# A change to a kernel

A Trainium2 kernel in Tile. Each change is traced through the code before it is run; then its result is given, and at the end why.

## The inputs

From the reference program:

~~~python
D_MODEL = 1024
BATCH = 1
SEQ = 512
DEPTH = 2
D_FF = 2816
PLE_DIM = 256
CONV_WIDTH = 3
CONV_CH = 512
S5_CH = 512
S5_GROUP = 16
S5_GROUPS = S5_CH // S5_GROUP
S5_STATE = 64
AB_IN = 3 * CONV_CH + S5_CH
N_HEADS = 8
HEAD_DIM = 128
N_KV_HEADS = 2
IDX_HEADS = 8
IDX_DIM = 64
TOPK_MAX = 256
Q_BLOCK = 128
C_SIZES = (N_HEADS * HEAD_DIM, N_KV_HEADS * HEAD_DIM, N_KV_HEADS * HEAD_DIM,
           IDX_HEADS * IDX_DIM, IDX_DIM, IDX_HEADS)
C_SPLITS = tuple(int(v) for v in np.cumsum(C_SIZES)[:-1])
C_IN = int(sum(C_SIZES))
ROPE_THETA = 500000.0
ROT_FRAC = 4
LN_EPS = 1e-5
DN_ALPHA = (2 * DEPTH) ** 0.25
DN_BETA = (8 * DEPTH) ** -0.25
N_EVEN = (DEPTH + 1) // 2
N_ODD = DEPTH // 2
kernel_name = 'hybrid_conv_s5_dsa_macaron_deepnorm'
~~~

The reference program's inputs, by name, type and shape:

~~~text
x: float32 [1, 512, 1024]
p: float32 [2, 1, 512, 256]
positions: int32 [1, 512]
ln_g: float32 [2, 3, 1024]
ln_b: float32 [2, 3, 1024]
ffn_w1: float32 [2, 2, 1024, 2816]
ffn_w3: float32 [2, 2, 1024, 2816]
ffn_w2: float32 [2, 2, 2816, 1024]
ple_w_proj: float32 [2, 256, 1024]
ple_w_gate: float32 [2, 1024, 1024]
ab_w_in: float32 [1, 1024, 2048]
ab_w_out: float32 [1, 1024, 1024]
conv_w: float32 [1, 3, 512]
s5_lam_re: float32 [1, 32, 64]
s5_lam_im: float32 [1, 32, 64]
s5_log_dt: float32 [1, 32]
s5_b_re: float32 [1, 32, 64, 16]
s5_b_im: float32 [1, 32, 64, 16]
s5_c_re: float32 [1, 32, 16, 64]
s5_c_im: float32 [1, 32, 16, 64]
s5_d: float32 [1, 512]
s5_w_glu: float32 [1, 512, 512]
s5_b_glu: float32 [1, 512]
c_w_in: float32 [1, 1024, 2120]
c_w_out: float32 [1, 1024, 1024]
~~~

## The kernel

This version passes the check below. Parts that the changes do not touch are left out, as marked.

~~~python
import math
from contextlib import ExitStack
import numpy as np
import concourse.bass as bass
import concourse.tile as tile
from concourse import mybir
from concourse._compat import with_exitstack
F = mybir.dt.float32
R = mybir.dt.float32r
I32 = mybir.dt.int32
AF = mybir.ActivationFunctionType
OP = mybir.AluOpType
P = 128
T = 512
HALF = T // 2
D = 1024
KD = D // P
FF = 2816
NF = FF // P
ALPHA = math.sqrt(2.0)
EPS = 1e-5
CHUNKS = ((0, 8), (8, 16), (16, 22))
TAIL = 4
WIDE = 1024
ROUND = 12582912.0
NEG = -3.0e38
TAKEN = -3.39e38
FAR = -1.0e30
TOPK = 128
WI_SCALE = 8 ** -0.5 * 64 ** -0.5
QK_SCALE = P ** -0.5
def short_parts(x, n):
    out = []
    for _ in range(n):
        m, e = math.frexp(x)
        part = math.ldexp(math.floor(m * 256), e - 8)
        out.append(part)
        x -= part
    return out + [float(np.float32(x))]
PI_PARTS = short_parts(math.pi, 4)
class Stream:
    LOAD, SPLIT = 6, 4
    def __init__(self, nc, ctx, tc, pieces):
        self.nc, self.pieces, self.n = nc, pieces, len(pieces)
        self.raw_pool = ctx.enter_context(tc.tile_pool(name="wraw", bufs=3))
        self.pool = ctx.enter_context(tc.tile_pool(name="wsplit", bufs=5))
        self.raw, self.got = {}, {}
        self.loaded = self.split = self.used = self.freed = 0
        self.lo_engine = nc.vector
    def _load(self):
        i = self.loaded
        t = self.raw[i] = self.raw_pool.tile([P, WIDE], F, name="wraw", tag="wraw")
        self.nc.sync.dma_start(t, self.pieces[i])
        self.loaded += 1
    def parts(self):
        return [self.pool.tile([P, WIDE], R, name=f"w{s}", tag=f"w{s}") for s in ("hi", "lo")]
    def cut(self, t, hi, lo):
        self.nc.scalar.copy(hi, t)
        self.lo_engine.tensor_sub(lo, t, hi.bitcast(F))
    def _split(self):
        i = self.split
        while self.loaded <= i:
            self._load()
        self.got[i] = self.parts()
        self.cut(self.raw.pop(i), *self.got[i])
        self.split += 1
    def half(self, i, h, split):
        c = slice(h * WIDE // 2, (h + 1) * WIDE // 2)
        if not split:
            if h == 0:
                self.raw[i] = self.raw_pool.tile([P, WIDE], F, name="wraw", tag="wraw")
                self.loaded += 1
            self.nc.sync.dma_start(self.raw[i][:, c], self.pieces[i][:, c])
            return
        if h == 0:
            self.got[i] = self.parts()
            self.split += 1
        self.cut(self.raw[i][:, c], *(x[:, c] for x in self.got[i]))
    def ahead(self):
        while self.loaded < min(self.n, self.freed + self.LOAD):
            self._load()
        while self.split < min(self.n, self.freed + self.SPLIT):
            self._split()
    def take(self):
        i = self.used
        while self.split <= i:
            self._split()
        self.used += 1
        return self.got.pop(i)
    def free(self, n=1):
        for _ in range(n):
            self.freed += 1
            self.ahead()
class Norm:
    def __init__(self, p, ln, h):
        self.p, self.ln, self.h = p, ln, h
        self.fwd, self.off = {}, {}
        self.st = p.work.tile([P, 2, 2, 6], F, name="lnst")
    def fwd_bank(self, q, c):
        if (q, c) not in self.fwd:
            self.fwd[q, c] = self.p.bank("L" if q == 0 else "D" if self.h and c else "U")
        return self.fwd[q, c]
    def transposes(self, js, qs=(0, 1)):
        p = self.p
        for q in qs:
            for j in js:
                t0 = self.h * HALF + q * P
                b = self.fwd_bank(q, j // 4)
                p.nc.tensor.transpose(b[:, (j % 4) * P:(j % 4 + 1) * P], p.u[:, j, t0:t0 + P], p.ident)
    def stats(self, c, qs=(0, 1)):
        for q in qs:
            self.p.nc.vector.bn_stats(self.st[:, q, c, :], self.fwd_bank(q, c))
    def variance(self):
        p, v = self.p, self.p.nc.vector
        self.mv = p.work.tile([P, 2, 2], F, name="lnmv")
        for q in range(2):
            v.bn_aggr(self.mv[:, q, :], self.st[:, q])
    def rstd(self):
        p, v, mv = self.p, self.p.nc.vector, self.mv
        n, y, z, m = (p.work.tile([P, 2], F, name=f"ln{s}") for s in "nyzm")
        v.tensor_scalar(n, mv[:, :, 1], EPS, None, op0=OP.add)
        v.tensor_scalar(y.bitcast(I32), n.bitcast(I32), 1, None, op0=OP.logical_shift_right)
        v.tensor_scalar(y.bitcast(I32), y.bitcast(I32), -1.0, float(0x5F3759DF), op0=OP.mult, op1=OP.add)
        v.tensor_scalar(n, n, -0.5, None, op0=OP.mult)
        for _ in range(3):
            for q in range(2):
                v.scalar_tensor_tensor(z[:, q:q + 1], y[:, q:q + 1], n[:, q:q + 1], y[:, q:q + 1],
                                       op0=OP.mult, op1=OP.mult)
            for q in range(2):
                v.scalar_tensor_tensor(y[:, q:q + 1], z[:, q:q + 1], 1.5, y[:, q:q + 1],
                                       op0=OP.add, op1=OP.mult)
        v.scalar_tensor_tensor(m, mv[:, :, 0], -1.0, y, op0=OP.mult, op1=OP.mult)
        self.ym = y, m
    def rows(self):
        p = self.p
        self.sc = [p.bank("U" if self.h == 0 else "L")[:, :HALF] for _ in range(2)]
        for i in (1, 0):
            for q in range(2):
                p.nc.tensor.transpose(self.sc[i][:, q * P:(q + 1) * P],
                                      self.ym[i][:, q:q + 1].to_broadcast([P, P]), p.ident)
    def part(self, jp):
        p = self.p
        js = slice(2 * jp, 2 * jp + 2)
        cols = slice(self.h * HALF, (self.h + 1) * HALF)
        return [x[:, js, cols] for x in (p.u, *p.x)]
    def offset(self, jp):
        p = self.p
        if jp % 2 == 0:
            t = p.work.tile([P, 2, T], F, name="lnt", tag="t4").rearrange("p s (q t) -> p s q t", q=2)
            self.off[jp], self.off[jp + 1] = t[:, 0], t[:, 1]
        for s in range(2):
            gam, bet = (p.lnw[:, self.ln, i, 2 * jp + s:2 * jp + s + 1] for i in range(2))
            p.nc.scalar.activation(self.off[jp][:, s], self.sc[1], AF.Identity, bias=bet, scale=gam)
    def scale(self, jp):
        p, v = self.p, self.p.nc.vector
        u = self.part(jp)[0]
        for s in range(2):
            gam = p.lnw[:, self.ln, 0, 2 * jp + s:2 * jp + s + 1]
            v.scalar_tensor_tensor(u[:, s], u[:, s], gam, self.sc[0], op0=OP.mult, op1=OP.mult)
    def out(self, jp):
        p = self.p
        u, hi, _ = self.part(jp)
        p.nc.vector.tensor_add(u, u, self.off.pop(jp))
        p.nc.scalar.copy(hi, u)
    def low(self, jp, engine=None):
        u, hi, lo = self.part(jp)
        (engine or self.p.nc.vector).tensor_sub(lo, u, hi.bitcast(F))
    def step(self, i):
        if i == 0:
            if self.h == 0:
                self.transposes((6, 7))
                self.stats(1)
            else:
                self.transposes((6, 7), (0,))
                self.transposes((4, 5, 6, 7), (1,))
                self.stats(1)
            self.variance()
        elif i == 3 + self.h:
            self.rows()
    def after(self, i):
        p, pool = self.p, self.p.nc.gpsimd
        if i == 0:
            if self.h:
                self.first.low(2)
            self.rstd()
            if self.h:
                self.first.low(3)
        i -= self.h
        if i == 3:
            self.offset(0)
            self.offset(1)
            self.scale(0)
            self.scale(1)
            self.out(0)
            if self.h:
                self.out(1)
            self.offset(2)
            self.low(0, None if self.h else pool)
        elif i == 4:
            self.offset(3)
            self.scale(2)
            if self.h == 0:
                self.out(1)
            else:
                self.low(1, pool)
        elif i == 5:
            if self.h == 0:
                self.low(1)
            self.scale(3)
            self.out(2)
            self.out(3)
        elif i == 6 and self.h:
            self.low(2)
            self.low(3)
class Program:
    def __init__(self, ctx, tc, a):
# ... lines 217 to 219 left out
        self.keep = ctx.enter_context(tc.tile_pool(name="keep", bufs=1))
        self.work = ctx.enter_context(tc.tile_pool(name="work", bufs=2))
        self.psum = ctx.enter_context(tc.tile_pool(name="psum", bufs=1, space=bass.MemoryType.PSUM))
        self.dram = ctx.enter_context(tc.tile_pool(name="dram", bufs=1, space=bass.MemoryType.DRAM))
        self.pairs = ctx.enter_context(tc.tile_pool(name="pairs", bufs=2))
        wts = a["wts"]
        pieces = [wts[i] for i in range(wts.shape[0])]
        self.ws = Stream(nc, ctx, tc, pieces)
        self.u = self.keep.tile([P, KD, T], F, name="u")
        self.ident = self.keep.tile([P, P], F, name="ident")
        self.lnw = self.keep.tile([P, 6, 2, KD], F, name="lnw")
        self.bgs = None
        self.pending = None
    def bank(self, tag):
        return self.psum.tile([P, T], F, name=tag, tag=tag, bufs={"U": 4, "D": 2, "L": 2}[tag])
    def pair(self):
        return tuple(self.pairs.tile([P, KD, T], R, name=f"x{s}", tag=f"x{s}") for s in "hl")
    def bg(self, n=1):
        for _ in range(n):
            if self.bgs is not None and next(self.bgs, self) is self:
                self.bgs = None
    def bg_all(self):
        while self.bgs is not None:
            self.bg()
    def mm(self, out, w, x, ks, xs, cols, first=True, last=True):
        (wh, wl), (xh, xl) = w, x
        n = len(ks)
        for i, (k, xk) in enumerate(zip(ks, xs)):
            s = slice(k * P, (k + 1) * P)
            for j, (p, q) in enumerate(((wh, xh), (wh, xl), (wl, xh))):
                self.nc.tensor.matmul(out, lhsT=p[:, s], rhs=q[:, xk, cols],
                                      start=first and i == 0 and j == 0,
                                      stop=last and i == n - 1 and j == 2)
    def token_major(self, out, w, n, t):
        per = KD // len(w)
        for k in range(KD):
            c = slice((k % per) * n, (k % per + 1) * n)
            xh, xl = (x[:, k, t * P:(t + 1) * P] for x in self.x)
            wh, wl = (x[:, c] for x in w[k // per])
            for j, (x, y) in enumerate(((xh, wh), (xh, wl), (xl, wh))):
                self.nc.tensor.matmul(out, lhsT=x, rhs=y, start=k == 0 and j == 0, stop=k == KD - 1 and j == 2)
    def whole(self):
        w = self.ws.take()
        b = self.bank("U")
        self.mm(b, w, self.x, range(KD), range(KD), slice(0, T))
        self.ws.free()
        return b
    def group(self, done):
        ws = self.ws
        w = [ws.take() for _ in range(4)]
        p = [self.bank("U") for _ in range(4)]
        for h in range(2):
            cols = slice(h * HALF, (h + 1) * HALF)
            step = 0
            for k0 in range(0, KD, 4):
                for m in range(0, 4, 2):
                    for k in range(k0, k0 + 4):
                        for q in (m, m + 1):
                            self.mm(p[q][:, cols], w[q], self.x, [k], [k], cols, k == 0, k == KD - 1)
                        if h == 0 and k % 2:
                            self.pending.step(step)
                            self.pending.after(step)
                            step += 1
                    if h and k0:
                        done(m, p[m:m + 2])
                        ws.free(2)
            ws.lo_engine = self.nc.vector
            ws.SPLIT = 4
    def group_whole(self, done):
        ws = self.ws
        w = [ws.take() for _ in range(4)]
        p = [self.bank("U") for _ in range(4)]
        for k in range(KD):
            for q in range(4):
                self.mm(p[q], w[q], self.x, [k], [k], slice(0, T), k == 0, k == KD - 1)
        ws.SPLIT = 4
        for m in range(0, 4, 2):
            done(m, p[m:m + 2])
            ws.free(2)
    def split_pair(self, pair, j, src, lo=None):
        nc = self.nc
        hi, low = pair
        nc.scalar.copy(hi[:, j, :], src)
        (lo or nc.gpsimd).tensor_sub(low[:, j, :], src, hi[:, j, :].bitcast(F))
    def begin(self):
        nc, ws = self.nc, self.ws
        self.x = self.pair()
        io = self.work.tile([P, P], I32, name="io", tag="t4")
        nc.gpsimd.iota(io, pattern=[[1, P]], base=0, channel_multiplier=-1)
        nc.vector.tensor_scalar(self.ident, io, 0.0, None, op0=OP.is_equal)
        b = self.bank("D")
        for _ in range(9):
            nc.tensor.matmul(b[:, :P], lhsT=self.ident, rhs=self.ident, start=True, stop=True)
        order = [(0, 0), 0, 1, 2, (0, 1), 3, 4, 5, (1, 0), (1, 1), 6, 7]
        for i in order:
            if isinstance(i, tuple):
                ws.half(*i, False)
            else:
                nc.sync.dma_start(self.u[:, i, :], self.a["x"][:, i, :])
        nc.scalar.dma_start(self.lnw, self.a["lnw"])
        for i in order:
            if isinstance(i, tuple):
                ws.half(*i, True)
            else:
                self.split_pair(self.x, i, self.u[:, i, :], nc.vector)
        ws.raw.clear()
        ws.ahead()
    def first_two(self, cut):
        ws = self.ws
        w = [ws.take() for _ in range(2)]
        b = [self.bank("U") for _ in range(2)]
        for k0, k1 in ((0, cut), (cut, KD)):
            for i in range(2):
                self.mm(b[i], w[i], self.x, range(k0, k1), range(k0, k1), slice(0, T), k0 == 0, k1 == KD)
        ws.free(2)
        return b
    def gate(self, pa, pb, g, i):
        nc = self.nc
        t = self.work.tile([P, 2, T], F, name="gt", tag="t4")
        nc.scalar.activation(t[:, 0], pa, AF.Silu)
        nc.vector.scalar_tensor_tensor(t[:, 1], t[:, 0], 0.5, pb, op0=OP.mult, op1=OP.mult)
        self.split_pair(g, i, t[:, 1])
    def ffn(self, ln, bg=0):
        ws = self.ws
        for c, (f0, f1) in enumerate(CHUNKS):
            g = self.pair()
            f = f0
            if c == 0 and ln:
                run = self.group if self.pending else self.group_whole
                run(lambda m, b: self.gate(b[0], b[1], g, m // 2))
                self.pending = None
                f += 2
            while f < f1:
                if f == 0 and ln == 0:
                    pa, pb = self.first_two(6)
                else:
                    pa = self.whole()
                    self.bg(bg)
                    pb = self.whole()
                self.bg(bg)
                self.gate(pa, pb, g, f - f0)
                f += 1
            n = f1 - f0
            if c < len(CHUNKS) - 1:
                for j in range(KD):
                    self.down(ws.take(), 0, g, range(n), j, c == 0)
                    ws.free()
                    self.bg(bg)
            else:
                self.bg_all()
                n -= TAIL
                per = KD // n
                for j in range(KD):
                    if j % per == 0:
                        w = ws.take()
                    self.down(w, (j % per) * n, g, range(n), j, False)
                    if j % per == per - 1:
                        ws.free()
                self.tail(g, n, ln)
    def down(self, w, k0, g, fs, j, first):
        d = self.bank("D")
        self.mm(d, w, g, range(k0, k0 + len(fs)), fs, slice(0, T))
        self.add_u(self.u[:, j, :], d, first)
    def add_u(self, u, d, first):
        if first:
            self.nc.vector.scalar_tensor_tensor(u, u, ALPHA, d, op0=OP.mult, op1=OP.add)
        else:
            self.nc.vector.tensor_add(u, u, d)
    def tail(self, g, g0, ln):
        ws, u = self.ws, self.u
        w = [ws.take() for _ in range(4)]
        ws.lo_engine = self.nc.gpsimd
        ws.SPLIT = 5
        ws.ahead()
        lns = [Norm(self, ln, h) for h in range(2)]
        lns[1].first = lns[0]
        for h in range(2):
            cols = slice(h * HALF, (h + 1) * HALF)
            if h == 1:
                self.x = self.pair()
            for jp in range(4):
                d = self.bank("D")
                for s in range(2):
                    o = d[:, s * HALF:(s + 1) * HALF]
                    self.mm(o, w[jp], g, range(s * TAIL, (s + 1) * TAIL), range(g0, g0 + TAIL), cols)
                    if h == 1:
                        lns[0].step(2 * jp + s)
                        if jp + s == 0:
                            lns[0].after(0)
                uu = u[:, 2 * jp:2 * jp + 2, cols]
                self.add_u(uu, d.rearrange("p (s t) -> p s t", s=2), False)
                if h == 0 and jp:
                    lns[0].transposes((2 * jp - 2, 2 * jp - 1))
                    if jp == 2:
                        lns[0].stats(0)
                elif jp >= 2:
                    if jp == 2:
                        lns[1].transposes(range(4))
                        lns[1].stats(0)
                    else:
                        lns[1].transposes((4, 5), (0,))
                if h == 1:
                    if jp:
                        lns[0].after(jp + 2)
                    ws.free()
        self.pending = lns[1]
    def exp_of(self, pool, out, x, shape):
        v = self.nc.vector
        n, r, e = (pool.tile(shape, F, name=f"ex{s}", tag=f"e{s}") for s in "nre")
        c = pool.tile(shape, F, name="exc", tag="ec")
# ... lines 430 to 446 left out
    def sin_cos(self, pool, sin, cos, x, shape):
        v = self.nc.vector
        n, r, q, s = (pool.tile(shape, F, name=f"sc{s}", tag=f"e{s}") for s in "nrec")
        src = x
# ... lines 451 to 482 left out
    def cmul(self, pool, out, a, b, shape, tag):
        v = self.nc.vector
        t = pool.tile(shape, F, name="cm", tag=tag)
# ... lines 486 to 490 left out
        t = pool.tile(shape, F, name="cm", tag=tag)
# ... lines 492 to 496 left out
    def s5_setup(self, es):
        nc, a = self.nc, self.a
        v = nc.vector
        pool = es.enter_context(self.tc.tile_pool(name="s5set", bufs=1))
        S = [P, 16]
        big = [pool.tile([P, 4096], F, name=f"big{i}", tag=f"big{i}") for i in range(2)]
        prm = pool.tile([P, 3, 16], F, name="prm")
        bc = pool.tile([P, 4, 16, 16], F, name="bc")
# ... lines 505 to 507 left out
        t = {k: pool.tile(S, F, name=f"s5{k}") for k in
# ... lines 509 to 535 left out
        self.s5r = self.keep.tile(S, F, name="s5r")
# ... lines 537 to 541 left out
        e = [[pool.tile(S, F, name=f"e{i}{s}") for s in "ri"] for i in range(2)]
        def square(out, x):
            v.tensor_mul(out[0], x[0], x[0])
            v.tensor_mul(t["x"], x[1], x[1])
            v.tensor_sub(out[0], out[0], t["x"])
            v.scalar_tensor_tensor(out[1], x[0], 2.0, x[1], op0=OP.mult, op1=OP.mult)
# ... lines 548 to 576 left out
        packs = self.s5d = [self.dram.tile([P, 3584], F, name=f"s5d{i}") for i in range(4)]
# ... lines 578 to 582 left out
        C = [P, 16, 16]
        ca = [x[:, :, None].to_broadcast(C) for x in (t["ar"], t["ai"])]
        cf = [x[:, :, None].to_broadcast(C) for x in (t["fr"], t["fi"])]
        bb = [[pool.tile(C, F, name=f"bb{i}{s}") for s in "ri"] for i in range(2)]
        b0 = [pool.tile([P, 16, 32], F, name=f"b0{s}") for s in "ri"]
# ... lines 588 to 591 left out
        yield
        def diagonal(dst, src, sign=None):
            for half in range(2):
                rows = slice(64 * half, 64 * half + 64)
                o = dst[rows, :, 16 * half:16 * half + 16]
                if sign is None:
                    v.tensor_copy(o, src[rows])
                else:
                    v.tensor_scalar(o, src[rows], sign, None, op0=OP.mult)
# ... lines 601 to 611 left out
        SB = big[0].rearrange("p (f r q s) -> p f r q s", f=4, r=2, q=4)
# ... lines 613 to 622 left out
        CB = big[1].rearrange("p (r i t c) -> p r i t c", r=2, i=16, t=4)
        nc.gpsimd.memset(big[1], 0.0)
        cc = [[pool.tile(C, F, name=f"bb{i}{s}") for s in "ri"] for i in range(2)]
        c0 = [pool.tile([P, 16, 32], F, name=f"c0{s}") for s in "ri"]
# ... lines 627 to 645 left out
        KB = big[0][:, :2048].rearrange("p (f q s) -> p f q s", f=4, q=4)
        nc.gpsimd.memset(KB, 0.0)
        skip = pool.tile([P, 16], F, name="skip")
# ... lines 649 to 675 left out
    def mixer_ab(self, ln):
        nc, ws, a = self.nc, self.ws, self.a
        v = nc.vector
        es = ExitStack()
        pool = es.enter_context(self.tc.tile_pool(name="ab", bufs=1))
        small = pool.tile([P, 16], F, name="small")
        nc.gpsimd.dma_start(small, a["abs"])
        bglu, cw = small[:, 0:4], small[:, 4:16].rearrange("p (c j) -> p c j", j=3)
        ut = [pool.tile([P, 4, P], F, name=f"ut{f}") for f in range(4)]
        us, z = {}, {}
        Y = self.pair()
        packs = {}
        def load(f):
            packs[f] = pool.tile([P, 3584], F, name="pack", tag="pack", bufs=2)
            nc.sync.dma_start(packs[f], self.s5d[f])
        load(0)
        load(1)
        def have_u(m, b):
            for i in range(2):
                us[m + i] = pool.tile([P, 4, P], F, name="us", tag="uz", bufs=4)
                nc.scalar.copy(us[m + i], b[i].rearrange("p (k t) -> p t k", t=4))
            if m == 0:
                along(0)
        def along(f):
            x = us.pop(f)
            turn_steps(lambda q, t: (ut[f][32 * t:32 * t + 32, q, :], x[32 * q:32 * q + 32, t, :]))
        def turn_steps(pair):
            for q in range(4):
                for t in range(4):
                    (nc.scalar.copy if t % 2 else nc.vector.tensor_copy)(*pair(q, t))
        self.group(have_u)
        self.pending = None
        hz = {}
        def states(f):
            pk = packs[f]
            SB = pk[:, 1024:2048].rearrange("p (r q s) -> p r q s", r=2, q=4)
            b = [self.bank("D") for _ in range(2)]
            uu = ut[f]
            for r in range(2):
                for q in range(4):
                    nc.tensor.matmul(b[r][:, q * P:(q + 1) * P], lhsT=SB[:, r, q, :], rhs=uu[:, q, :],
                                     start=True, stop=True)
            c, s = pk[:, 0:512], pk[:, 512:1024]
            t1 = self.work.tile([P, 2, T], F, name="m1", tag="t4")
            t2 = self.work.tile([P, 2, T], F, name="m2", tag="t4")
            zz = pool.tile([P, 2, T], F, name="zz")
            v.tensor_mul(t1[:, 0], b[0], c)
            v.tensor_mul(t1[:, 1], b[1], s)
            nc.gpsimd.tensor_add(zz[:, 0], t1[:, 0], t1[:, 1])
            v.tensor_mul(t2[:, 0], b[1], c)
            v.tensor_mul(t2[:, 1], b[0], s)
            nc.gpsimd.tensor_sub(zz[:, 1], t2[:, 0], t2[:, 1])
            for r in range(2):
                for q in range(4):
                    x = zz[:, r, q * P:(q + 1) * P]
                    v.tensor_tensor_scan(x, self.s5r[:, 4 * f + q:4 * f + q + 1].to_broadcast([P, P]), x, 0.0,
                                         op0=OP.mult, op1=OP.add)
            h = pool.tile([P, 2, 4, P + 2], F, name="hz", tag="hz", bufs=2)
            hz[f] = h
            nc.gpsimd.memset(h[:, :, :, 0:1], 0.0)
            t1 = self.work.tile([P, 2, T], F, name="m1", tag="t4")
            t2 = self.work.tile([P, 2, T], F, name="m2", tag="t4")
            v.tensor_mul(t1[:, 0], zz[:, 0], c)
            nc.gpsimd.tensor_mul(t1[:, 1], zz[:, 1], s)
            nc.gpsimd.tensor_mul(t2[:, 0], zz[:, 0], s)
            v.tensor_mul(t2[:, 1], zz[:, 1], c)
            t1, t2 = (t.rearrange("p r (q k) -> p r q k", q=4) for t in (t1, t2))
            v.tensor_sub(h[:, 0, :, 1:P + 1], t1[:, 0], t1[:, 1])
            nc.gpsimd.tensor_add(h[:, 1, :, 1:P + 1], t2[:, 0], t2[:, 1])
        def output(f):
            pk = packs.pop(f)
            CB = pk[:, 2048:3072].rearrange("p (r q s) -> p r q s", r=2, q=4)
            KB = pk[:, 3072:3584].rearrange("p (q s) -> p q s", q=4)
            b = self.bank("L")
            h = hz.pop(f)
            for q in range(4):
                o = b[:, q * P:(q + 1) * P]
                nc.tensor.matmul(o, lhsT=KB[:, q], rhs=ut[f][:, q], start=True, stop=False)
                for r in range(2):
                    nc.tensor.matmul(o, lhsT=CB[:, r, q], rhs=h[:, r, q, 0:P], start=False, stop=r == 1)
            y = self.work.tile([P, 4, P], F, name="y", tag="t4")
            nc.scalar.activation(y.rearrange("p q k -> p (q k)"), b, AF.Gelu_apprx_tanh)
            z[f] = pool.tile([P, T], F, name="z", tag="uz", bufs=4)
            zf = z[f].rearrange("p (k t) -> p t k", t=4)
            turn_steps(lambda q, t: (zf[32 * q:32 * q + 32, t, :], y[32 * t:32 * t + 32, q, :]))
            self.split_pair(Y, 4 + f, z[f])
            if f + 2 < 4:
                load(f + 2)
        conv = {}
        def hc(ct):
            b = self.whole()
            conv[ct] = pool.tile([P, T], F, name="hc")
            nc.scalar.copy(conv[ct], b)
        def gc(ct):
            b = self.whole()
            uu = pool.tile([P, T + 2], F, name="uu")
            vv = pool.tile([P, T], F, name="vv")
            nc.gpsimd.memset(uu[:, 0:2], 0.0)
            v.tensor_mul(uu[:, 2:], conv[ct], b)
            conv[ct] = vv
            v.tensor_scalar(vv, uu[:, 0:T], cw[:, ct, 0:1], None, op0=OP.mult)
            for j in (1, 2):
                v.scalar_tensor_tensor(vv, uu[:, j:j + T], cw[:, ct, j:j + 1], vv, op0=OP.mult, op1=OP.add)
        def gb(ct):
            b = self.whole()
            vv = conv.pop(ct)
            v.tensor_mul(vv, vv, b)
            self.split_pair(Y, ct, vv)
        plan = [(hc, 0), (along, 1), (states, 0), (along, 2), (gc, 0), (along, 3), (states, 1), (gb, 0), (hc, 1),
                (output, 0), (gc, 1), (output, 1), (gb, 1), (states, 2), (hc, 2), (gc, 2), (states, 3), (gb, 2),
                (hc, 3), (output, 2), (gc, 3), (output, 3), (gb, 3)]
        for f, i in plan:
            f(i)
        banks = []
        for i in range(2):
            w = ws.take()
            for s in range(2):
                b = self.bank("U")
                self.mm(b, w, Y, range(4 * s, 4 * s + 4), range(4, 8), slice(0, T))
                banks.append(b)
            ws.free()
        for f in range(4):
            t = self.work.tile([P, 2, T], F, name="gl", tag="t4")
            nc.scalar.activation(t[:, 0], banks[f], AF.Sigmoid, bias=bglu[:, f:f + 1])
            v.tensor_mul(t[:, 1], t[:, 0], z[f])
            self.split_pair(Y, 4 + f, t[:, 1])
        for j in range(KD):
            if j % 2 == 0:
                w = ws.take()
            self.down(w, (j % 2) * 4, Y, range(4), j, True)
            if j % 2:
                ws.free()
        self.tail(Y, 4, ln)
        es.close()
    def rope_setup(self, pool):
        nc, a = self.nc, self.a
        v = nc.vector
        S = [P, T]
        cst = pool.tile([P, 4], F, name="ropec")
        nc.gpsimd.dma_start(cst, a["ropec"])
        pi = pool.tile(S, I32, name="posi", tag="er")
        nc.gpsimd.dma_start(pi, bass.AP(tensor=a["pos"].tensor, offset=a["pos"].offset, ap=[[0, P], [1, T]]))
        yield
        pf = pool.tile(S, F, name="posf")
        v.tensor_copy(pf, pi)
        yield
        ang = pool.tile(S, F, name="ang")
# ... lines 823 to 829 left out
    def turn(self, x, adder=None):
        nc = self.nc
        sin, cos = self.rope[1]
        sh = self.work.tile([P, 2, T], F, name="sh", tag="t4")
        nc.vector.stream_shuffle(sh[:, 0], x, [r ^ 8 if r < 16 else r for r in range(32)])
        nc.vector.tensor_mul(sh[:, 0], sh[:, 0], sin)
        adder = adder or nc.gpsimd
        adder.tensor_mul(sh[:, 1], x, cos)
        adder.tensor_add(x, sh[:, 0], sh[:, 1])
    def mixer_dsa(self, ln):
        nc, ws = self.nc, self.ws
        v = nc.vector
        es = ExitStack()
        pool = es.enter_context(self.tc.tile_pool(name="dsa", bufs=1))
        qi = pool.tile([P, 4, T], F, name="qi", tag="wide", bufs=2)
        ki = pool.tile([P, T], F, name="ki")
        q = pool.tile([P, 8, T], F, name="q")
        k = pool.tile([P, 2, T], F, name="k")
        vs = pool.tile([P, 4, 2 * P], F, name="vs")
        wi = pool.tile([P, 4, 8], F, name="wi")
        bias = [pool.tile([P, (i + 1) * P], F, name=f"bias{i}") for i in range(4)]
# ... lines 851 to 853 left out
        def have(dst, b):
            nc.scalar.copy(dst, b)
            self.turn(dst)
# ... lines 857 to 861 left out
        wt = self.work.tile([8, T], F, name="wt", tag="t4")
        nc.scalar.activation(wt, b[64:72], AF.Copy, scale=WI_SCALE)
        self.turn(ki, v)
        ws.lo_engine = nc.gpsimd
        def weights_in():
            b = self.bank("L")
            for t in range(4):
                nc.tensor.transpose(b[:, 8 * t:8 * t + 8], wt[:, t * P:(t + 1) * P], self.ident[:8, :8])
            nc.scalar.copy(wi, b[:, :32].rearrange("p (t h) -> p t h", h=8))
        def values_in(ts):
            for t in ts:
                b = self.bank("U")
                self.token_major(b[:, :256], wv, 256, t)
                nc.scalar.copy(vs[:, t], b[:, :256])
        def index(i):
            n = (i + 1) * P
            sc = bias[i]
            for h in range(8):
# ... lines 880 to 883 left out
                r = pool.tile([P, T], F, name="relu", bufs=4)
# ... lines 885 to 891 left out
        m8 = {i: pool.tile([P, 8], F, name=f"m8{i}") for i in (1, 2, 3)}
        def choose(n, tiles):
            for _ in range(n):
                for i in tiles:
                    v.max(m8[i], bias[i])
                for i in tiles:
                    v.match_replace(bias[i], in_to_replace=m8[i], in_values=bias[i], imm_value=TAKEN)
        turned = {}
        def head(dst, part, g):
            w = ws.take()
            b = self.bank("U")
            for i in range(KD):
                self.mm(b, w, self.x, [i], [i], slice(0, T), i == 0, i == KD - 1)
                if i == KD - 1:
                    ws.free()
                    if part == 0:
                        turned[g] = self.work.tile([P, 2, T], F, name="tr", tag="t4")
                    nc.scalar.copy(dst, b)
                    nc.scalar.copy(turned[g][32 * part:32 * part + 32, 0], b[:32])
                yield
        def run(part):
            for _ in part:
                pass
        def turn_heads(dsts, g):
            sin, cos = self.rope[0]
            x = turned.pop(g)
            r = slice(0, 32 * len(dsts))
            sh = self.work.tile([P, 2, T], F, name="sh", tag="t4")
            v.stream_shuffle(sh[r, 0], x[r, 0], [(i + 16) % 32 for i in range(32)])
            v.tensor_mul(sh[r, 0], sh[r, 0], sin[r])
            v.tensor_mul(sh[r, 1], x[r, 0], cos[r])
            for i, d in enumerate(dsts):
                q4 = slice(32 * i, 32 * i + 32)
                nc.gpsimd.tensor_add(d[:32], sh[q4, 0], sh[q4, 1])
# ... lines 926 to 940 left out
        def chosen(i):
            v.tensor_scalar(bias[i], bias[i], -3.2e38, FAR, op0=OP.is_gt, op1=OP.mult)
# ... lines 943 to 949 left out
        O = self.pair()
        pr = {}
        def other_heads():
            for h in (5, 6, 7):
                yield from head(q[:, h], h - 4, 1)
# ... lines 955 to 968 left out
        def score(i, g, r):
            n = (i + 1) * P
            if r == 0:
                pr[i, g] = [pool.tile([P, 4, T], F, name="pt", tag="wide", bufs=2)]
                pr[i, g] += [pool.tile([P, 4], F, name=x, bufs=2) for x in ("mx", "sm")]
# ... lines 974 to 981 left out
        def normal(i, g, r0):
            pt, _, s = pr[i, g]
            v.reciprocal(s[:, r0:r0 + 2], s[:, r0:r0 + 2])
            for r in (r0, r0 + 1):
                x = pt[:, r, :(i + 1) * P]
                v.tensor_scalar(x, x, s[:, r:r + 1], None, op0=OP.mult)
        o, tt = {}, {}
        def turn_back(i, g, c):
            if c > i:
                return
            b = self.bank("L")
            for r in range(4):
                nc.tensor.transpose(b[:, r * P:(r + 1) * P], pr[i, g][0][:, r, c * P:(c + 1) * P], self.ident)
            tt[c] = pool.tile([P, T], F, name="relu", bufs=4)
            (nc.scalar.copy if c % 2 or g + i < 3 else v.tensor_copy)(tt[c], b)
        def values(i, g, c):
            if c > i:
                return
            if c == 0:
                o[i, g] = self.bank("D")
            nc.tensor.matmul(o[i, g], lhsT=vs[:, c, g * P:(g + 1) * P], rhs=tt.pop(c), start=c == 0, stop=c == i)
        def done(i, g):
            pr.pop((i, g))
            oo = [x[:, 4 * g:4 * g + 4, i * P:(i + 1) * P] for x in O]
            b = o.pop((i, g)).rearrange("p (r t) -> p r t", r=4)
            nc.scalar.copy(oo[0], b)
            v.tensor_sub(oo[1], b, oo[0].bitcast(F))
        def step(s, last, fills, rounds=(0,) * 5, late=False, turn=False):
            def fill(i):
                for _ in range(fills[i]):
                    next(filler, None)
                for _ in range(rounds[i]):
                    next(rest, None)
            S = (lambda r: score(*s, r)) if s else lambda r: None
            N = (lambda r: normal(*s, r)) if s else lambda r: None
            B = (lambda c: turn_back(*last, c)) if last else lambda c: None
            V = (lambda c: values(*last, c)) if last else lambda c: None
            S(0)
            S(1)
            fill(0)
            B(0)
            S(2)
            B(1)
            fill(1)
            if turn:
                turn_heads([q[:, h] for h in range(4, 8)], 1)
            V(0)
            if not late:
                S(3)
            B(2)
            N(0)
            fill(2)
            V(1)
            B(3)
            fill(3)
            V(2)
            V(3)
            if last:
                done(*last)
            if late:
                S(3)
            N(2)
            fill(4)
        def last_rounds():
            for i in range(11):
                choose(1, (3,) if i else (2, 3))
                if i in (0, 10):
                    chosen(3 if i else 2)
                yield
        filler, rest = other_heads(), last_rounds()
        step((0, 0), None, (2, 2, 3, 4, 2), (0, 1, 1, 0, 1))
        step((1, 0), (0, 0), (2, 2, 3, 2, 2), (0, 1, 1, 1, 0))
        filler = project(0)
        step((2, 0), (1, 0), (0, 0, 0, 0, 3), (0, 0, 0, 0, 1), turn=True)
        step((0, 1), (2, 0), (2, 2, 0, 2, 3), (0, 1, 1, 0, 0))
        step((1, 1), (0, 1), (4, 2, 2, 1, 2), (0, 1, 0, 0, 0))
        step((2, 1), (1, 1), (1, 3, 1, 0, 0), (0, 1, 0, 0, 0))
        step((3, 0), (2, 1), (2, 1, 2, 2, 0))
        filler = project(1)
        step((3, 1), (3, 0), (0, 0, 0, 0, 8), late=True)
        step(None, (3, 1), (2, 3, 3, 3, 3))
        for _ in filler:
            pass
        ws.lo_engine = v
        self.tail(O, 4, ln)
        es.close()
    def embed_load(self, layer, es):
        nc = self.nc
        pool = es.enter_context(self.tc.tile_pool(name=f"ple{layer}", bufs=1))
        pt = pool.tile([P, 2, T], F, name="pt")
        nc.gpsimd.dma_start(pt, self.a["p"][layer])
        self.pp_raw = pt
        self.pp_in = tuple(pool.tile([P, 2, T], R, name=f"p{s}") for s in "hl")
        self.pp = pool.tile([P, KD, T], F, name="pp")
    def embed_split(self):
        for j in range(2):
            self.split_pair(self.pp_in, j, self.pp_raw[:, j])
        yield
    def embed(self, last):
        nc, ws = self.nc, self.ws
        v = nc.vector
        for j in range(KD):
            if j % 4 == 0:
                w = ws.take()
            b = self.bank("U")
            self.mm(b, w, self.pp_in, range((j % 4) * 2, (j % 4) * 2 + 2), range(2), slice(0, T))
            if j % 4 == 3:
                ws.free()
            self.pending.step(j)
            nc.scalar.copy(self.pp[:, j], b)
            self.pending.after(j)
        self.pending = None
        ws.SPLIT, ws.lo_engine = 4, v
        new = None if last else self.pair()
        banks = self.first_two(4)
        for j in range(KD):
            if j > 1:
                w = ws.take()
            if j == 4 and not last:
                ws.SPLIT = 5
            t = self.work.tile([P, 2, T], F, name="pl", tag="t4")
            for cols in ([slice(0, HALF), slice(HALF, T)] if last and j == KD - 1 else [slice(0, T)]):
                if j < 2:
                    b = banks[j]
                else:
                    b = self.bank("U")
                    self.mm(b[:, cols], w, self.x, range(KD), range(KD), cols)
                u = self.u[:, j, cols]
                nc.scalar.activation(t[:, 0, cols], b[:, cols], AF.Sigmoid)
                v.tensor_mul(t[:, 1, cols], t[:, 0, cols], self.pp[:, j, cols])
                v.tensor_add(u, u, t[:, 1, cols])
                if last:
                    nc.sync.dma_start(self.a["out"][:, j, cols], u)
            if j > 1:
                ws.free()
            if not last:
                self.split_pair(new, j, self.u[:, j], v)
        self.x = new
def tiles_of(w):
    k, m = w.shape
    return list(w.reshape(k // P, P, m // P, P).transpose(2, 1, 0, 3).reshape(m // P, P, k))
def cut_rows(w, k0, k1):
    k, m = w.shape
    n = 8 // (k1 - k0)
    w = w.reshape(k // P, P, m // P, P)[k0:k1].transpose(1, 2, 0, 3)
    return [w[:, j:j + n].reshape(P, 1024) for j in range(0, m // P, n)]
def pieces_ffn(w1, w3, w2):
    out = []
    a = [tiles_of(w) for w in (w1, w3)]
    for c, (f0, f1) in enumerate(CHUNKS):
        for f in range(f0, f1):
            out += [a[0][f], a[1][f]]
        if c < len(CHUNKS) - 1:
            out += cut_rows(w2, f0, f1)
        else:
            out += cut_rows(w2, f0, f1 - TAIL) + cut_rows(w2, f1 - TAIL, f1)
    return out
def pieces_ab(w_in, w_glu, w_out):
    t = tiles_of(w_in)
    out = t[12:16]
    for c in range(4):
        out += [t[c], t[8 + c], t[4 + c]]
    return out + cut_rows(w_glu, 0, 4) + cut_rows(w_out, 0, 4) + cut_rows(w_out, 4, 8)
def pieces_ple(wp, wg):
    return cut_rows(wp, 0, 2) + tiles_of(wg)
def features(x):
    t, d = x.shape
    return np.ascontiguousarray(x.T.reshape(d // P, P, t).transpose(1, 0, 2))
def s5_layout(lam_re, lam_im, log_dt, b_re, b_im, c_re, c_im):
    def states(x):
        return x.reshape(16, P).T
    prm = np.stack([states(lam_re), states(lam_im), states(np.repeat(log_dt[:, None], 64, 1))], 1)
    bc = [x.reshape(16, P, 16).transpose(1, 0, 2) for x in (b_re, b_im)]
    bc += [x.transpose(0, 2, 1).reshape(16, P, 16).transpose(1, 0, 2) for x in (c_re, c_im)]
    return np.ascontiguousarray(prm), np.ascontiguousarray(np.stack(bc, 1))
def pieces_dsa(w_in, w_out):
    def rows(w):
        return w.reshape(-1, P, w.shape[1]).transpose(1, 0, 2).reshape(P, -1)
    key = np.zeros((D, P), np.float32)
    key[:, :72] = w_in[:, 2048:2120]
    out = tiles_of(w_in[:, 1536:2048]) + tiles_of(key)
    out += [rows(w_in[:512, 1280:1536]), rows(w_in[512:, 1280:1536])]
    out += tiles_of(w_in[:, 1024:1280]) + tiles_of(w_in[:, :1024])
    return out + cut_rows(w_out, 0, 4) + cut_rows(w_out, 4, 8)
def columns(x):
    return x.reshape(-1, P).T
def rope_constants():
    out = np.zeros((P, 4), np.float32)
    for i, (dim, size) in enumerate(((32, 32), (16, 64))):
        half = dim // 2
        inv = (500000.0 ** (-np.arange(0, dim, 2, dtype=np.float32) / dim)).astype(np.float32)
        for at in range(0, P, size):
            out[at:at + dim, i] = np.concatenate([inv, inv])
            out[at:at + half, 2 + i] = -1.0
            out[at + half:at + dim, 2 + i] = 1.0
    return out
@with_exitstack
def trunk(ctx, tc, a):
# ... lines 1180 to 1193 left out
    pool = es.enter_context(tc.tile_pool(name="rope", bufs=1))
    p.rope = [[pool.tile([P, T], F, name=f"rope{i}{s}") for s in "sc"] for i in range(2)]
    tmp = ExitStack()
    p.bgs = p.rope_setup(tmp.enter_context(tc.tile_pool(name="ropetmp", bufs=1)))
# ... lines 1198 to 1207 left out
def device_inputs(z):
# ... lines 1209 to 1223 left out
    return {
        "wts": np.stack(pieces), "x": features(z["x"][0]),
        "p": np.stack([features(z["p"][i, 0]) for i in range(2)]), "pos": c(z["positions"][0].astype(np.int32)),
        "lnw": c(lnw), "abs": c(small), "s5p": s5p, "s5d": c(np.tile(z["s5_d"][0].reshape(16, 32).T, (4, 1))), "s5bc": s5bc, "ropec": rope_constants(),
    }
def kernel(**inputs):
# ... lines 1230 to 1233 left out
    a = {n: nc.dram_tensor(n, x.shape, mybir.dt.from_np(x.dtype), kind="ExternalInput").ap()
         for n, x in arrays.items()}
    a["out"] = nc.dram_tensor("out", (P, KD, T), F, kind="ExternalOutput").ap()
# ... lines 1237 to 1242 left out
~~~

## The check

Each version is built for the chip and then run in the instruction-level simulator with its race detector on. The run must end, and the outputs must be finite and agree with the reference within bounds. A version can fail by a data race, a semaphore race, a deadlock, NaN or inf, wrong values, a read of memory that it has not written, or a refusal by the build. The simulator fills memory that was never written with NaN and refuses most reads of bytes that still belong to an earlier tile. Tile gives a tile its slot at its first write; tiles of one tag take their slots in the order in which the code first writes them, while other ready work may be reordered; a deadlock over slots is found when the kernel is built.

## Change 1, to the kernel above

~~~diff
--- before.py
+++ after.py
@@ -123,12 +123,9 @@
         v.tensor_scalar(y.bitcast(I32), y.bitcast(I32), -1.0, float(0x5F3759DF), op0=OP.mult, op1=OP.add)
         v.tensor_scalar(n, n, -0.5, None, op0=OP.mult)
         for _ in range(3):
-            for q in range(2):
-                v.scalar_tensor_tensor(z[:, q:q + 1], y[:, q:q + 1], n[:, q:q + 1], y[:, q:q + 1],
-                                       op0=OP.mult, op1=OP.mult)
-            for q in range(2):
-                v.scalar_tensor_tensor(y[:, q:q + 1], z[:, q:q + 1], 1.5, y[:, q:q + 1],
-                                       op0=OP.add, op1=OP.mult)
+            v.tensor_mul(z, y, y)
+            v.tensor_mul(z, z, n)
+            v.scalar_tensor_tensor(y, z, 1.5, y, op0=OP.add, op1=OP.mult)
         v.scalar_tensor_tensor(m, mv[:, :, 0], -1.0, y, op0=OP.mult, op1=OP.mult)
         self.ym = y, m
     def rows(self):
@@ -162,9 +159,9 @@
         u, hi, _ = self.part(jp)
         p.nc.vector.tensor_add(u, u, self.off.pop(jp))
         p.nc.scalar.copy(hi, u)
-    def low(self, jp, engine=None):
+    def low(self, jp):
         u, hi, lo = self.part(jp)
-        (engine or self.p.nc.vector).tensor_sub(lo, u, hi.bitcast(F))
+        self.p.nc.vector.tensor_sub(lo, u, hi.bitcast(F))
     def step(self, i):
         if i == 0:
             if self.h == 0:
@@ -178,7 +175,6 @@
         elif i == 3 + self.h:
             self.rows()
     def after(self, i):
-        p, pool = self.p, self.p.nc.gpsimd
         if i == 0:
             if self.h:
                 self.first.low(2)
@@ -195,14 +191,14 @@
             if self.h:
                 self.out(1)
             self.offset(2)
-            self.low(0, None if self.h else pool)
+            self.low(0)
         elif i == 4:
             self.offset(3)
             self.scale(2)
             if self.h == 0:
                 self.out(1)
             else:
-                self.low(1, pool)
+                self.low(1)
         elif i == 5:
             if self.h == 0:
                 self.low(1)
@@ -230,6 +226,7 @@
         self.lnw = self.keep.tile([P, 6, 2, KD], F, name="lnw")
         self.bgs = None
         self.pending = None
+        self.late = []
     def bank(self, tag):
         return self.psum.tile([P, T], F, name=tag, tag=tag, bufs={"U": 4, "D": 2, "L": 2}[tag])
     def pair(self):
@@ -263,6 +260,7 @@
         b = self.bank("U")
         self.mm(b, w, self.x, range(KD), range(KD), slice(0, T))
         self.ws.free()
+        self.lows()
         return b
     def group(self, done):
         ws = self.ws
@@ -296,11 +294,17 @@
         for m in range(0, 4, 2):
             done(m, p[m:m + 2])
             ws.free(2)
-    def split_pair(self, pair, j, src, lo=None):
-        nc = self.nc
+    def split_pair(self, pair, j, src, now=False):
         hi, low = pair
-        nc.scalar.copy(hi[:, j, :], src)
-        (lo or nc.gpsimd).tensor_sub(low[:, j, :], src, hi[:, j, :].bitcast(F))
+        self.lows()
+        self.nc.scalar.copy(hi[:, j, :], src)
+        self.late.append((low[:, j, :], src, hi[:, j, :].bitcast(F)))
+        if now:
+            self.lows()
+    def lows(self):
+        for out, src, hi in self.late:
+            self.nc.vector.tensor_sub(out, src, hi)
+        self.late = []
     def begin(self):
         nc, ws = self.nc, self.ws
         self.x = self.pair()
@@ -321,7 +325,7 @@
             if isinstance(i, tuple):
                 ws.half(*i, True)
             else:
-                self.split_pair(self.x, i, self.u[:, i, :], nc.vector)
+                self.split_pair(self.x, i, self.u[:, i, :], True)
         ws.raw.clear()
         ws.ahead()
     def first_two(self, cut):
@@ -360,6 +364,7 @@
                 self.gate(pa, pb, g, f - f0)
                 f += 1
             n = f1 - f0
+            self.lows()
             if c < len(CHUNKS) - 1:
                 for j in range(KD):
                     self.down(ws.take(), 0, g, range(n), j, c == 0)
@@ -388,7 +393,6 @@
     def tail(self, g, g0, ln):
         ws, u = self.ws, self.u
         w = [ws.take() for _ in range(4)]
-        ws.lo_engine = self.nc.gpsimd
         ws.SPLIT = 5
         ws.ahead()
         lns = [Norm(self, ln, h) for h in range(2)]
@@ -721,10 +725,10 @@
             zz = pool.tile([P, 2, T], F, name="zz")
             v.tensor_mul(t1[:, 0], b[0], c)
             v.tensor_mul(t1[:, 1], b[1], s)
-            nc.gpsimd.tensor_add(zz[:, 0], t1[:, 0], t1[:, 1])
+            v.tensor_add(zz[:, 0], t1[:, 0], t1[:, 1])
             v.tensor_mul(t2[:, 0], b[1], c)
             v.tensor_mul(t2[:, 1], b[0], s)
-            nc.gpsimd.tensor_sub(zz[:, 1], t2[:, 0], t2[:, 1])
+            v.tensor_sub(zz[:, 1], t2[:, 0], t2[:, 1])
             for r in range(2):
                 for q in range(4):
                     x = zz[:, r, q * P:(q + 1) * P]
@@ -736,12 +740,12 @@
             t1 = self.work.tile([P, 2, T], F, name="m1", tag="t4")
             t2 = self.work.tile([P, 2, T], F, name="m2", tag="t4")
             v.tensor_mul(t1[:, 0], zz[:, 0], c)
-            nc.gpsimd.tensor_mul(t1[:, 1], zz[:, 1], s)
-            nc.gpsimd.tensor_mul(t2[:, 0], zz[:, 0], s)
+            v.tensor_mul(t1[:, 1], zz[:, 1], s)
+            v.tensor_mul(t2[:, 0], zz[:, 0], s)
             v.tensor_mul(t2[:, 1], zz[:, 1], c)
             t1, t2 = (t.rearrange("p r (q k) -> p r q k", q=4) for t in (t1, t2))
             v.tensor_sub(h[:, 0, :, 1:P + 1], t1[:, 0], t1[:, 1])
-            nc.gpsimd.tensor_add(h[:, 1, :, 1:P + 1], t2[:, 0], t2[:, 1])
+            v.tensor_add(h[:, 1, :, 1:P + 1], t2[:, 0], t2[:, 1])
         def output(f):
             pk = packs.pop(f)
             CB = pk[:, 2048:3072].rearrange("p (r q s) -> p r q s", r=2, q=4)
@@ -786,6 +790,7 @@
                 (hc, 3), (output, 2), (gc, 3), (output, 3), (gb, 3)]
         for f, i in plan:
             f(i)
+        self.lows()
         banks = []
         for i in range(2):
             w = ws.take()
@@ -799,6 +804,7 @@
             nc.scalar.activation(t[:, 0], banks[f], AF.Sigmoid, bias=bglu[:, f:f + 1])
             v.tensor_mul(t[:, 1], t[:, 0], z[f])
             self.split_pair(Y, 4 + f, t[:, 1])
+        self.lows()
         for j in range(KD):
             if j % 2 == 0:
                 w = ws.take()
@@ -1076,10 +1082,11 @@
     def embed_split(self):
         for j in range(2):
             self.split_pair(self.pp_in, j, self.pp_raw[:, j])
-        yield
+            yield
     def embed(self, last):
         nc, ws = self.nc, self.ws
         v = nc.vector
+        self.lows()
         for j in range(KD):
             if j % 4 == 0:
                 w = ws.take()
@@ -1115,7 +1122,7 @@
             if j > 1:
                 ws.free()
             if not last:
-                self.split_pair(new, j, self.u[:, j], v)
+                self.split_pair(new, j, self.u[:, j], True)
         self.x = new
 def tiles_of(w):
     k, m = w.shape
~~~

### Trace

1. Hunks in order.
   - `rstd`: per-column scalar operations become whole `[P, 2]` operations on `z`, `y`, `n`.
   - `low` and `after`: the engine argument goes; the lows run on VectorE.
   - `__init__`: `self.late = []`.
   - `whole`: `self.lows()` after `free()`.
   - `split_pair`: the hi copy is immediate, the low subtraction is queued; `lows()` emits the queue.
   - `begin`: passes `True` for `now`.
   - `ffn`: `lows()` before the downs.
   - `tail`: weight lows stay on VectorE.
   - `states`: GpSimd adds and multiplies on `zz`, `t1`, `t2`, `h` move to VectorE.
   - `mixer_ab`: `lows()` after the plan and after the GLU loop.
   - `embed_split`: yields per j; `embed`: `lows()` first, and `True` in the last loop.

2. Newton step. The old form computed z = (y·n)·y; the new one computes z = (y·y)·n, then y = (z + 1.5)·y. With n = -0.5·(var + eps) these are the same to rounding. Shapes: `n`, `y`, `z` are all `[P, 2]`. The operands are SBUF fp32 starting at partition 0, so the two-input quadrant hazard that the Trainium skill describes on its VectorE page does not arise. The in-place `y` is an aligned same-address update, not a shifted overlap. Values hold.

3. Names. After `p, pool = ...` is removed, does `after` still use either? Its printed body calls `self.first.low`, `self.rstd`, `self.offset`, `self.scale`, `self.out` and `self.low` only. `self.low(0)` and `self.low(1)` match the new signature. Printed `split_pair` callers pass three arguments or `True`. No caller passes an engine as the fourth argument any more.

4. Norm order. For h=0, `after(3)` runs `out(0)` then `low(0)`; `after(4)` runs `out(1)`; `after(5)` runs `low(1)`, `out(2)`, `out(3)`. The second norm's `after(0)` runs `first.low(2)` and `first.low(3)`. In `group`, that call comes at h=0, k=1, before the k=4 matmuls are written. For h=1, i=4 gives `out(0)`, `out(1)`, `low(0)`; i=5 `low(1)`; i=6 `out(2)`, `out(3)`; i=7 `low(2)`, `low(3)`. All eight steps are inside h=0 of `group`, so the h=1 columns are written before they are read.

5. Is any queued low emitted after a matmul that reads it? In `ffn`, a gate queues g index i. The next `whole()` emits it after matmuls that read `self.x`, not g. The chunk's last gate (f=7, 15, 21) is flushed by `self.lows()` ahead of the `down` calls. In the last chunk that line also precedes the TAIL matmuls, which use g entries 2 to 5. Nothing reads g earlier.

6. Slots of `t4`, two buffers. Plain gate: tile A is queued, the next `whole()` flushes it before tile B is made. `group_whole`: m=0 writes A and queues it; m=2 writes B, whose `split_pair` flushes A first; the next `whole()` flushes B. Only two tiles are ever held. In `group`, the `lnt` tiles belong to h=0 steps and the gates to h=1, k0=4; `off.pop` has consumed all four parts by step 7. Background work between has `rope_setup` and `s5_setup` with their own pools in the printed lines; parts of both are left out.

7. `mixer_ab` queue. `gb(0)` queues `vv`; `hc(1)` flushes it before `gc(1)` writes the single-slot `vv`. `output(0)` queues `z[0]`; `gc(1)` flushes. `output(1)` queues `z[1]`; `gb(1)`'s `whole` flushes, then `vv` is queued and lives across `states(2)` until `hc(2)` flushes it, before `gc(2)`. `gb(2)` to `hc(3)`, `output(2)` to `gc(3)`, `output(3)` to `gb(3)` repeat this. The last `vv` is flushed by `self.lows()` before `banks = []`; the GLU matmuls over Y indices 4 to 7 find complete lows, since `gb(3)`'s `whole` flushed `z[3]`.

8. GLU loop. f=0 rewrites Y hi 4 and queues its low with tile A; f=1 fills tile B, then `split_pair` emits A's low; f=2 may take A's slot. f=3 is flushed by the added `lows()` before the first `down`. The rewritten Y bytes were read by the GLU matmuls, written earlier in the code, and Tile tracks that WAR hazard. No entry's hi is overwritten while queued: z's low for index 4+f was flushed long before the GLU copy.

9. `embed_split`. j=0 queues pp index 0 and yields. A following `whole`, j=1's `split_pair`, or `embed` flushes it. If `bg_all` drains the generator after ffn's own flush, the entry survives `tail`; `embed` opens with `self.lows()` ahead of its first `pp_in` matmul. The pool lifetime and call order are in trunk's left-out lines; on the printed lines `embed` is the only reader.

10. Can VectorE block itself now that weight lows go there? In `tail`, four pieces are held and SPLIT=5 fills the fifth of five slots, free after earlier downs. Those downs depend on g lows and `add_u` calls written before. At h=1, jp, `ws.free()` splits into the slot released by that jp's matmuls, whose D banks are freed by `add_u` instructions already written. The low after them on the in-order VectorE queue is not needed by those matmuls. In `embed`, `ws.free()` at j=3 waits for the j=3 matmul, which needs a U bank. Banks 0 to 2 are drained by ScalarE copies written earlier. No wait turns back on a later instruction.

11. In `whole`, `free()` writes a weight split before the queued g lows. That split waits for a slot freed by matmuls on `self.x`; with SPLIT=4 of five slots it waits on an older piece. The low's consumers, the downs, come later. This order is acyclic.

12. `states`. All sources are SBUF tiles on VectorE; the products with `b[0]` and `b[1]` have one PSUM input each. `zz` is written in both halves before the scan. `h` columns 1..128 are written on VectorE and column 0 by the GpSimd memset; `output` reads 0..127. Tile's semaphores order each of the two writers before the matmul.

13. `begin`: each call runs copy, append and flush at once, so `self.late` is empty before `ahead()`. The final `embed` loop does the same for `new`, complete before `self.x = new`. `mixer_dsa`'s printed lines make no `split_pair` call; some of its lines are left out.

14. Weighing: no fault was reached. The riskiest new access is the last queued low of a gate group, read by `down` matmuls; `self.lows()` after `n = f1 - f0` closes it. The GLU equivalent is closed by the `lows()` before `for j in range(KD)`. What remains is unseen lines and scheduling over `t4`. The forecast is a pass.

Verdict before the run: it passes the check (chance of passing: 87 in 100).

### Result

The version passed the check. It also gave the right result on a Trainium2 chip.

## Why change 1 passed

A near version deadlocked:

~~~text
DeadlockException: Deadlock detected!
Tile wraw_4282 (needed by I-4283, InstDMACopy from kernel.py::53) is waiting for a slot of tag 'wraw' (without tag= or offset=, a tile's tag is its name) of pool 'wraw' (bufs=3); all of that tag's slots are held by wraw_4162, wraw_4194, wraw_4248.
Tile gl_4208 (needed by I-4209, InstActivation from kernel.py::803) is waiting for a slot of tag 't4' of pool 'work' (bufs=2); all of that tag's slots are held by gl_4200, gl_4204.
Tile D_4254 (needed by I-4255, InstMatmult from kernel.py::247) is waiting for a slot of tag 'D' (without tag= or offset=, a tile's tag is its name) of pool 'psum' (bufs=2); all of that tag's slots are held by D_4220, D_4234.
[cut]
~~~

From that version to this one:

~~~diff
--- before.py
+++ after.py
@@ -297,4 +297,5 @@
     def split_pair(self, pair, j, src, now=False):
         hi, low = pair
+        self.lows()
         self.nc.scalar.copy(hi[:, j, :], src)
         self.late.append((low[:, j, :], src, hi[:, j, :].bitcast(F)))
~~~

The easiest place to break was the GLU loop in `mixer_ab`. It makes four `gl` tiles of tag `t4`, and pool `work` has `bufs=2`. Each trip queues a low whose source is `t[:, 1]`, so a tile stays live until that subtraction is emitted.

The line that keeps this right is `self.lows()` at the top of `split_pair`. Trip f=1 emits the low of f=0, so trip f=2 has a slot; f=2 does the same for f=1. The `self.lows()` after the loop then emits only the low of f=3.

The near version lacks that line. All four lows wait for the flush after the loop, so the third tile has no slot: `gl_4208` waits while `gl_4200` and `gl_4204` hold both. Their release needs subtractions that the code places after the third tile's first write.

The count of two slots comes from the code, and the order of first writes from the rules under "The check"; the message shows both slots held. The `D` and `wraw` waits are likely consequences: `add_u` and the weight lows are written later for VectorE.

The trace in hindsight. The forecast was right. Step 8 decided it: "f=1 fills tile B, then `split_pair` emits A's low; f=2 may take A's slot" is what the near version's message confirms. Recounted: four `gl` tiles, two slots, at most two live. The last step ranks the gate groups' last low as riskiest; the near version broke at the GLU slots instead, which step 8 had already closed. The pass settles the doubt over `t4` scheduling for this build. Steps 6 and 9 rested partly on left-out lines of `rope_setup`, `s5_setup` and `trunk`, and said so.

To carry over. When a change defers the last read of a rotating tile into a queue, count the tiles first written between two flushes against the tag's `bufs`, in every loop that feeds the queue and has no flush of its own.
